# A change to a kernel

A Trainium2 kernel in raw Bass for eight cores. Each change is traced through the code before it is run; then its result is given, and at the end why.

## The inputs

From the reference program:

~~~python
D_MODEL = 1024
BATCH = 4
SEQ = 8192
DEPTH = 1
DEC_BATCH = 32
DEC_SEQ = 4
PAST_LEN = 16384
D_MIX = D_MODEL
D_LRU = D_MIX // 2
N_LRU_BLOCKS = 8
LRU_BLOCK = D_LRU // N_LRU_BLOCKS
CONV_WIDTH = 4
LRU_C = 8.0
D_ATTN = D_MIX - D_LRU
N_HEADS = 8
HEAD_DIM = D_ATTN // N_HEADS
DILATED_PATTERNS = ((128, 1), (512, 4), (2048, 16))
MAX_WINDOW = max(w for w, _ in DILATED_PATTERNS)
Q_BLOCK = 128
D_FF = -(-8 * D_MODEL // (3 * 256)) * 256
D_IN = 2 * D_LRU + 3 * D_ATTN
RMS_EPS = 1e-6
def setup_inputs(seed: int = 0) -> dict:
    key = jax.random.key(seed)
    ks = jax.random.split(key, 24)
    f32 = jnp.float32
    w_buf = min(MAX_WINDOW, PAST_LEN)
    nrm = lambda k, shape, s: jax.random.normal(k, shape, f32) * s
    u_a = jax.random.uniform(ks[10], (DEPTH, D_LRU), f32, minval=0.9, maxval=0.999)
    a_base = u_a ** (1.0 / LRU_C)
    lam = jnp.log(a_base) - jnp.log1p(-a_base)
    return {
        'x_prompt': nrm(ks[0], (BATCH, SEQ, D_MODEL), 1.0),
        'x_sample': nrm(ks[1], (DEC_BATCH, DEC_SEQ, D_MODEL), 1.0),
        'state_conv': nrm(ks[2], (DEPTH, DEC_BATCH, CONV_WIDTH - 1, D_LRU), 1.0),
        'state_lru': nrm(ks[3], (DEPTH, DEC_BATCH, D_LRU), 0.5),
        'cache_k': nrm(ks[4], (DEPTH, DEC_BATCH, w_buf, N_HEADS, HEAD_DIM), 1.0),
        'cache_v': nrm(ks[5], (DEPTH, DEC_BATCH, w_buf, N_HEADS, HEAD_DIM), 1.0),
        'norm_mix': 1.0 + nrm(ks[6], (DEPTH, D_MODEL), 0.01),
        'w_in': nrm(ks[7], (DEPTH, D_MODEL, D_IN), D_MODEL ** -0.5),
        'conv_w': nrm(ks[8], (DEPTH, CONV_WIDTH, D_LRU), CONV_WIDTH ** -0.5),
        'conv_b': nrm(ks[9], (DEPTH, D_LRU), 0.01),
        'lru_w_a': nrm(ks[11], (DEPTH, N_LRU_BLOCKS, LRU_BLOCK, LRU_BLOCK), LRU_BLOCK ** -0.5),
        'lru_b_a': nrm(ks[12], (DEPTH, D_LRU), 0.01),
        'lru_w_x': nrm(ks[13], (DEPTH, N_LRU_BLOCKS, LRU_BLOCK, LRU_BLOCK), LRU_BLOCK ** -0.5),
        'lru_b_x': nrm(ks[14], (DEPTH, D_LRU), 0.01),
        'lru_lambda': lam,
        'out_norm_lru': 1.0 + nrm(ks[15], (DEPTH, D_LRU), 0.01),
        'out_norm_attn': 1.0 + nrm(ks[16], (DEPTH, D_ATTN), 0.01),
        'w_out': nrm(ks[17], (DEPTH, D_MIX, D_MODEL), D_MIX ** -0.5),
        'norm_ffn': 1.0 + nrm(ks[18], (DEPTH, D_MODEL), 0.01),
        'w_gate': nrm(ks[19], (DEPTH, D_MODEL, D_FF), D_MODEL ** -0.5),
        'w_up': nrm(ks[20], (DEPTH, D_MODEL, D_FF), D_MODEL ** -0.5),
        'w_down': nrm(ks[21], (DEPTH, D_FF, D_MODEL), D_FF ** -0.5),
        'norm_final': 1.0 + nrm(ks[22], (D_MODEL,), 0.01),
    }
~~~

## The kernel

This version passes the check below. Parts that the changes do not touch are left out, as marked.

~~~python
from contextlib import ExitStack
import numpy as np
import ml_dtypes
import concourse.bass as bass
import concourse.mybir as mybir
from concourse.bass_utils import run_bass_kernel_spmd
F32 = mybir.dt.float32
BF16 = mybir.dt.bfloat16
AF = mybir.ActivationFunctionType
ALU = mybir.AluOpType
D = 1024
DL = 512
NH = 8
DH = 64
DFF = 2816
NFF = 22
DIN = 2560
TOK = 4096
SUB = 512
HALO = 4096
KVH = 2048
EPS = 1e-6
VW = NH * 65
VR = 4 * 192
SMP = 16
RING = 8
STEP = 88
UNITS = 7
NU = 4 * UNITS
TILES1 = [(0, 0), (1, 0), (1, 1), (2, 1), (2, 2), (3, 2), (3, 3), (4, 3)]
PIECES = [("kv", kc) for kc in range(8)] + [("gq", kc) for kc in range(8)] + [("wo", kc) for kc in range(8)]
# ... lines 32 to 34 left out
    def __init__(self, sem, step, known):
        self.sem = sem
        self.step = step
        self.known = known
        self.seen = {}
    def on(self, *event):
        assert event not in self.seen, event
        self.seen[event] = self.step * (len(self.seen) + 1)
        return self.sem, self.step
    def at(self, *event):
        return self.sem, (1 if self.known is None else self.known[event])
# ... lines 46 to 96 left out
def emit(nc, known):
    def din(name, shape, dt=F32):
        return nc.dram_tensor(name, list(shape), dt, kind="ExternalInput").ap()
    def dout(name, shape, dt=F32):
        return nc.dram_tensor(name, list(shape), dt, kind="ExternalOutput").ap()
    def dscr(name, shape, dt=BF16):
        return nc.dram_tensor(name, list(shape), dt, kind="Internal").ap()
# ... lines 104 to 150 left out
    def sig(name, step=1):
        sigs[name] = Sig(st.enter_context(nc.semaphore(name)), step, known and known[name])
        return sigs[name]
    def slots(name, n):
        return [sig("%s_%d" % (name, i), 16) for i in range(n)]
    with st:
        def sb(name, shape, dt=F32):
            return st.enter_context(nc.sbuf_tensor(name, list(shape), dt))
        psum = st.enter_context(nc.psum_tensor("psum", [128, 4096], F32))
        def bank(b, n=1):
            return psum[:, b * 512:(b + n) * 512]
        def bankb(b):
            return psum[:, b * 512:(b + 1) * 512].bitcast(BF16)
# ... lines 164 to 202 left out
        def view(mem, off, shape, dt=F32):
            n = int(np.prod(shape[1:]))
            size = 4 if dt == F32 else 2
            v = mem[:, off // 2:(off + n * size) // 2]
            if dt == F32:
                v = v.bitcast(F32)
            if len(shape) == 3:
                v = v.rearrange("p (a b) -> p a b", b=shape[2])
            elif len(shape) == 4:
                v = v.rearrange("p (a b c) -> p a b c", b=shape[2], c=shape[3])
            return v
# ... lines 214 to 218 left out
        E = [view(mem_g, 38912 + 2048 * i, [128, 1024], BF16) for i in range(3)]
# ... lines 220 to 242 left out
        ylru = view(mem_q, 12288, [128, 4, SUB], BF16)
        sg = [view(mem_q, 8192 + 2048 * i, [128, SUB]) for i in range(2)]
        u_odd = view(mem_q, 0, [128, 4, SUB + 3])
        mem_x = sb("mem_x", [128, 8192 // 2], BF16)
# ... lines 247 to 294 left out
        dve_gates, act_gates, pe_gates = sig("dve_gates"), sig("act_gates"), sig("pe_gates")
        pe_att, act_att, dve_att = sig("pe_att"), sig("act_att"), sig("dve_att")
        pool_sq = sig("pool_sq")
        pe_mix, act_mix, pool_mix, dve_mix = sig("pe_mix"), sig("act_mix"), sig("pool_mix"), sig("dve_mix")
        pe_ffn, act_ffn, pool_ffn, dve_ffn = sig("pe_ffn"), sig("act_ffn"), sig("pool_ffn"), sig("dve_ffn")
        pe_smp, act_smp, dve_smp = sig("pe_smp"), sig("act_smp"), sig("dve_smp")
        block = st.enter_context(nc.Block())
        def tokens(n):
            return (16, 1, 16) if n == SMP else (128, 4, SUB)
        def P(n):
            return 4 * (n % 2)
        def Q(n):
            return 4 - 4 * (n % 2)
        def u_of(n):
            return u_odd if n < 8 and n % 2 else u_main
        def tmp_of(n, c):
            return halo_t[c] if n < 8 else u_main[:, c, 3:3 + SUB]
        def xslot(n, blk):
            return blk % 2 if n <= 8 else 0
        def window(kind, j):
            return j % 2 + (2 if kind == "v" else 0)
        def gbank(n, i):
            return i % 4 if n < 8 else P(n) + i % 2
        def evac_by_act(n, kind):
            return kind in "ugs" or (kind == "v" and n != SMP)
        def tile_is(i):
            n, k = 8 + i // STEP, i % STEP
            return 0 <= i and k < 86 and not (n == SMP and k < 20)
        def tile_used(i):
            n, k = 8 + i // STEP, i % STEP
            if k < 12:
                return pe_proj.at(n + 1, "ugq"[k // 4], k % 4)
            if k < 16:
                return pe_proj.at(n + 1, "k", k - 12) if n + 1 < 12 else pe_proj.at(n + 1, "w", 0 if n + 1 == SMP else 3)
            if k < 20:
                return pe_proj.at(n + 1, "s", 3) if n + 1 == SMP else pe_proj.at(n + 1, "v", 3)
            if k < 64:
                return pe_ffn.at(n, "gu"[k % 2], (k - 20) // 2)
            return pe_ffn.at(n, "d", k - 64)
        def slot_of(n, k):
            return (STEP * (n - 8) + k) % RING
        def arrived(n, k):
            return ring_in[slot_of(n, k)].at(n, k)
        def sp_setup(sp):
            def one(out, in_):
                sp.dma_start(out=out, in_=in_).then_inc(*const_in.on(len(const_in.seen)))
            def few(out, in_):
                sp.dma_start(out=out, in_=in_, allow_slow_non_contiguous=True).then_inc(*const_in.on(len(const_in.seen)))
# ... lines 343 to 389 left out
        def sp_V(sp, n):
            for i in range(4):
                sp.wait_ge(*v_out[i].at(n))
            if n == 4:
                sp.wait_ge(*pool_w.at(NP1 - 1))
            if n >= 9:
                sp.wait_ge(*pe_att.at(n - 1, "pv", NU - 1))
            row = (n - 4) * SUB
            sp.dma_start(out=Vr[:, n % 5, :], in_=Vscr[row:row + SUB, :].rearrange("(p r) c -> p (r c)", r=4)).then_inc(*vr_in[n % 5].on(n))
# ... lines 399 to 413 left out
        def sp_res(sp, n, blk):
            bs, nb, NT = tokens(n)
            if blk >= 2:
                sp.wait_ge(*dve_mix.at(n, "x1", blk - 2, 1, 0))
            elif n == 8:
                sp.wait_ge(*pe_proj.at(8, "v", 3))
            else:
                sp.wait_ge(*pe_ffn.at(n - 1, "d", 21))
            src = x_smp[0:16, :] if n == SMP else xs[n * SUB + blk:(n + 1) * SUB:4, :]
            sp.dma_start(out=xres[blk % 2][0:bs], in_=src).then_inc(*xres_in[blk % 2].on(n, blk))
        def sp_y(sp, n, blk):
            bs, nb, NT = tokens(n)
            dst = o_ys[0:16, :] if n == SMP else o_y[(n - 8) * SUB + blk:(n - 7) * SUB:4, :]
            sp.wait_ge(*dve_ffn.at(n, "y", blk))
            sp.dma_start(out=dst, in_=y_st[blk % 2][0:bs]).then_inc(*y_out[blk % 2].on(n, blk))
        def sp_AC(sp, n):
# ... lines 430 to 463 left out
        def sp_DB(sp, n):
            if n == 7:
                return
            if n == 8:
                sp.wait_ge(*wd_out.at(NFF - 1))
            for k in range(64, 86):
                sp_tile(sp, n, k)
# ... lines 471 to 510 left out
        def tbank(n, blk):
            return 6 + blk % 2 if n <= 8 else Q(n) + 2
# ... lines 513 to 530 left out
        def pe_groups(pe, n, first, end):
            bs, nb, NT = tokens(n)
            every = groups(n)
            for i in range(first, min(end, len(every))):
                kind, j = every[i]
                pb = gbank(n, i)
                deep = 4 if n < 8 else 2
                if i == 0:
                    pe.wait_ge(*dve_norm.at(n, "xnT", nb - 1))
                if i >= deep:
                    was, wj = every[i - deep]
                    if evac_by_act(n, was):
                        pe.wait_ge(*act_proj.at(n, was, wj))
                    if not evac_by_act(n, was) or (was == "v" and n >= 12):
                        pe.wait_ge(*dve_proj.at(n, was, wj))
                elif 0 < n <= 8:
                    was, wj = groups(n - 1)[len(groups(n - 1)) - 4 + i]
                    pe.wait_ge(*act_proj.at(n - 1, was, wj))
                elif n > 8 and i == 0:
                    pe.wait_ge(*act_att.at(n - 1, "exp", NU - 1))
                if n <= 8:
                    w = wres
                    if i == 0 and n == 0:
                        pe.wait_ge(*dve_setup.at("u", 6))
                        pe.wait_ge(*act_setup.at("u", 7))
                    if n == 4 and i == 4:
                        pe.wait_ge(*pool_w.at(7))
                    if n == 8 and i == 4:
                        pe.wait_ge(*pool_w.at(15))
                else:
                    w = ring
                if kind in "vws":
                    k = 12 if kind == "w" else 16
                    if n > 8 and (kind == "w" or (kind == "v" and j == 0)):
                        for t in range(k, k + 4):
                            pe.wait_ge(*arrived(n - 1, t))
                    k0 = k if n <= 8 else slot_of(n - 1, k)
                    rows = slice(4 * j, 4 * j + 4) if kind == "s" else slice(j * bs, (j + 1) * bs)
                    m_rows = 4 if kind == "s" else bs
                    for kc in range(8):
                        m = pe.matmul(bank(pb)[0:m_rows, :].rearrange("p (c d) -> p c d", c=4), lhsT=xnT[:, kc, rows], rhs=w[:, k0:k0 + 4, kc, :],
                                      start=(kc == 0), stop=(kc == 7))
                else:
                    k = 4 * "ugqk".index(kind) + j
                    if n > 8:
                        pe.wait_ge(*arrived(n - 1, k))
                    k0 = k if n <= 8 else slot_of(n - 1, k)
                    for kc in range(8):
                        m = pe.matmul(bank(pb)[:, 0:NT], lhsT=w[:, k0, kc, :], rhs=xnT[:, kc, 0:NT], start=(kc == 0), stop=(kc == 7))
                m.then_inc(*pe_proj.on(n, kind, j))
        def gate_bank(n, x):
            return (4 if n < 8 else P(n)) + x
        def pe_gate(pe, n, c):
            src = s_ucb[:, c, :] if n == SMP else ucb[c % 2]
            NT = tokens(n)[2]
# ... lines 586 to 599 left out
        def pe_scores(pe, n, g):
            c, u = g // UNITS, g % UNITS
            b0 = P(n - 1)
            if g == 0:
                pe.wait_ge(*dve_proj.at(n, "k", 3))
                if n > 8:
                    pe.wait_ge(*dve_ffn.at(n - 1, "h", NFF - 1))
            else:
                pe.wait_ge(*act_att.at(n, "exp", g - 1))
            for i in range(4):
                for e in range(2):
                    qh = qT[e * 64:e * 64 + 64, c, :]
                    out = bank(b0 + e)[:, i * 128:(i + 1) * 128]
                    if u < 2:
                        kb, qb = TILES1[4 * u + i]
# ... lines 615 to 623 left out
        def pe_values(pe, n, g):
            c, u = g // UNITS, g % UNITS
            b0 = P(n - 1) + 2
            if g == 0:
                for kb in range(5):
# ... lines 629 to 634 left out
            for i in range(4):
                for e in range(2):
                    ob = bank(b0 + e)
                    hs = c * 192 + e * 64
                    ex = E[g % 3][:, e * 512 + i * 128:e * 512 + (i + 1) * 128]
                    if u < 2:
                        kb, qb = TILES1[4 * u + i]
                        m = pe.matmul(ob.rearrange("p (r t) -> p r t", r=4)[:, :, 32 * qb:32 * qb + 32], lhsT=V1[:, (4 * n + kb - 1) % 5, hs:hs + 128],
                                      rhs=ex.rearrange("p (r t) -> p r t", r=4), start=(u == 0 and i == 0), stop=False, skip_group_check=True)
                    else:
                        r, kb = (u - 2, i + 1) if u < 6 else (i, 0)
                        m = pe.matmul(ob[:, r * 128:(r + 1) * 128], lhsT=Vr[:, (n - 4 + kb) % 5, r * VR + hs:r * VR + hs + 128],
                                      rhs=ex, start=False, stop=(u == 6 and i == 3), skip_group_check=True)
            m.then_inc(*pe_att.on(n, "pv", g))
        def pe_ssq(pe, n):
            bs, nb, NT = tokens(n)
            sq = bank(Q(n) + 3)
            pe.wait_ge(*pool_sq.at(n, "l", 3))
            pe.wait_ge(*pool_sq.at(n, "a", 3))
            for blk in range(nb):
                ts = slice(blk * bs, (blk + 1) * bs)
                for z, src in ((0, ysl), (1, ysa)):
                    for c in range(4):
                        m = pe.matmul(sq[0:bs, 2 * blk + z:2 * blk + z + 1], lhsT=src[:, c, ts], rhs=ones_b[:, 0:1], start=(blk == 0 and z == 0 and c == 0),
                                      stop=(blk == nb - 1 and z == 1 and c == 3), skip_group_check=True)
            m.then_inc(*pe_mix.on(n, "ssq"))
        def pe_out(pe, n, blk):
            bs, nb, NT = tokens(n)
            ts = slice(blk * bs, (blk + 1) * bs)
            if blk == 0:
                pe.wait_ge(*dve_gates.at(n, "ylru", 3))
                if n == SMP:
                    pe.wait_ge(*dve_smp.at("head", 7))
                else:
                    pe.wait_ge(*dve_att.at(n, "y", 3, 1))
                if n == 8:
                    pe.wait_ge(*pool_w.at(NP1 - 1))
                    pe.wait_ge(*dve_gates.at(8, "w", 3))
                    pe.wait_ge(*dve_norm.at(9, "xnT", 3))
                else:
                    pe.wait_ge(*dve_ffn.at(n - 1, "add", 1, 3))
            for h in range(2):
                if blk > 0:
                    pe.wait_ge(*dve_mix.at(n, "x1", blk - 1, h, 1))
                for z, y in ((0, ylru), (1, yatt)):
                    for c in range(4):
                        m = pe.matmul(bank(P(n) + 2 * h + z)[0:bs, :], lhsT=y[:, c, ts], rhs=w_out_bf[:, 4 * z + c, h * 512:(h + 1) * 512], start=(c == 0), stop=(c == 3))
                    m.then_inc(*pe_mix.on(n, "out", blk, h, z))
        def pe_T2(pe, n, blk):
            bs, nb, NT = tokens(n)
            pv = bankb(Q(n) + 2)
            pe.wait_ge(*dve_mix.at(n, "xnb", blk))
            if blk > 0:
                pe.wait_ge(*dve_mix.at(n, "x2T", blk - 1))
            for kc in range(8):
                m = pe.transpose(pv[:, kc * 128:kc * 128 + bs], c_xnb[blk % 2][0:bs, kc * 128:(kc + 1) * 128], ident_b[0:bs, 0:bs])
            m.then_inc(*pe_mix.on(n, "xT", blk))
        def pe_AC(pe, n):
            if n == SMP:
                pe_ssq(pe, n)
                pe_out(pe, n, 0)
                pe_T2(pe, n, 0)
                return
            m = n + 1
            pe_groups(pe, m, 0, 2)
            pe_ssq(pe, n)
            pe_out(pe, n, 0)
            pe_groups(pe, m, 2, 4)
            pe_out(pe, n, 1)
            pe_T2(pe, n, 0)
            pe_groups(pe, m, 4, 6)
            pe_out(pe, n, 2)
            pe_T2(pe, n, 1)
            pe_groups(pe, m, 6, 8)
            pe_out(pe, n, 3)
            pe_groups(pe, m, 8, 10)
            pe_T2(pe, n, 2)
            pe_groups(pe, m, 10, 13)
            pe_T2(pe, n, 3)
            pe_groups(pe, m, 13, 99)
        def pe_GU(pe, n):
            NT = tokens(n)[2]
            if n >= 8:
                pe.wait_ge(*dve_mix.at(n, "x2T", tokens(n)[1] - 1))
            for f in range(NFF):
                if n >= 8:
                    b0 = P(n) + 2 * (f % 2)
                    for w, wait in (("g", act_ffn), ("u", dve_ffn)):
                        k = 20 + 2 * f + (w == "u")
                        pe.wait_ge(*arrived(n, k))
                        if f >= 2:
                            (pe.wait_ge(*act_ffn.at(n, "sg", f - 2)) if w == "g" else pe.wait_ge(*dve_ffn.at(n, "h", f - 2)))
                        for kc in range(8):
                            m = pe.matmul(bank(b0 + (w == "u"))[:, 0:NT], lhsT=ring[:, slot_of(n, k), kc, :], rhs=xn2T[:, kc, 0:NT], start=(kc == 0), stop=(kc == 7))
                        m.then_inc(*pe_ffn.on(n, w, f))
                if f in (3, 5, 7, 9) and n + 1 <= SMP:
                    pe_gate(pe, n + 1, (f - 3) // 2)
                if f in (8, 12, 16, 20) and n + 2 <= SMP and (f - 8) // 4 < tokens(n + 2)[1]:
                    pe_T(pe, n + 2, (f - 8) // 4)
        def pe_down(pe, n, j):
            bs, nb, NT = tokens(n)
            i, p, f = j // 2, j // NFF, j % NFF
            k = 64 + i
            if f % 2 == 0:
                pe.wait_ge(*arrived(n, k))
            if p == 0:
                pe.wait_ge(*dve_ffn.at(n, "h", f))
            if j == 0 and n + 1 <= SMP:
                pe.wait_ge(*dve_gates.at(n + 1, "w", 3))
                if n + 2 <= SMP:
                    pe.wait_ge(*dve_norm.at(n + 2, "xnT", tokens(n + 2)[1] - 1))
            wd = ring[:, slot_of(n, k), :, :].rearrange("p a b -> p (a b)")
            for blk in range(nb):
                if j == NFF:
                    pe.wait_ge(*dve_ffn.at(n, "add", 0, blk))
                m = pe.matmul(bank(Q(n) + blk)[0:bs, :], lhsT=hmid[:, f, blk * bs:(blk + 1) * bs], rhs=wd[:, (f % 2) * 512:(f % 2 + 1) * 512],
                              start=(f == 0), stop=(f == NFF - 1))
            if f % 2 == 1:
                m.then_inc(*pe_ffn.on(n, "d", i))
        def lead(g):
            return 12 + 4 * (g // UNITS) + (20 * (g - g // UNITS) + 23) // 24
        def pe_DB(pe, n):
            if n == SMP:
                for j in range(2 * NFF):
                    pe_down(pe, n, j)
                return
            if n + 1 == SMP:
                for q in range(4):
                    for j in range(11 * q, 11 * q + 4):
                        pe_down(pe, n, j)
                    pe_smp_keys(pe, q)
                    for j in range(11 * q + 4, 11 * q + 7):
                        pe_down(pe, n, j)
                    pe_smp_scores(pe, q)
                    for j in range(11 * q + 7, 11 * q + 11):
                        pe_down(pe, n, j)
                    pe_smp_values(pe, q)
                pe.wait_ge(*dve_smp.at("rz"))
                pe.matmul(bank(4)[0:64, 0:128], lhsT=ones_f[64:65, 0:64], rhs=s_rz[64:65, 0:128], start=True, stop=True).then_inc(*pe_smp.on("one"))
                return
            done = 0
            if n >= 8:
                for done in range(4):
                    pe_down(pe, n, done)
                done = 4
            pe_scores(pe, n + 1, 0)
            for g in range(NU):
                if n >= 8:
                    while done < lead(g):
                        pe_down(pe, n, done)
                        done += 1
                if g + 1 < NU:
                    pe_scores(pe, n + 1, g + 1)
                pe_values(pe, n + 1, g)
        def pe_smp_keys(pe, q):
            for j in range(8):
                pe.wait_ge(*ck_in[j].at(q))
                if j > 0:
                    pe.wait_ge(*act_smp.at(q, "kT", j - 1))
                elif q > 0:
                    pe.wait_ge(*act_smp.at(q - 1, "kT", 7))
                else:
                    pe.wait_ge(*dve_ffn.at(15, "h", NFF - 1))
                for c in range(4):
                    m = pe.transpose(bank(6)[:, c * 128:(c + 1) * 128], kc_f[:, j, c * 128:(c + 1) * 128], ident_f[:])
                m.then_inc(*pe_smp.on(q, "kT", j))
        def pe_smp_scores(pe, q):
            pe.wait_ge(*act_smp.at(q, "kT", 7))
            if q > 0:
                pe.wait_ge(*act_smp.at(q - 1, "E", 1))
            else:
                pe.wait_ge(*dve_proj.at(SMP, "k", 3))
            for j in range(8):
                for h in range(NH):
                    c, po, par = h // 2, (h % 2) * 64, h % 2
                    col = (j * 4 + h // 2) * 4
                    pe.matmul(bank(4 + par)[:, col:col + 4], lhsT=KTc[po:po + 64, j, c, :], rhs=qT[po:po + 64, c, q * 4:(q + 1) * 4], start=True, stop=True)
            for h in range(NH):
                c, po, par = h // 2, (h % 2) * 64, h % 2
                col = (32 + h // 2) * 4
                m = pe.matmul(bank(4 + par)[0:4, col:col + 4], lhsT=kT_s[po:po + 64, c, q * 4:(q + 1) * 4], rhs=qT[po:po + 64, c, q * 4:(q + 1) * 4], start=True, stop=True)
            m.then_inc(*pe_smp.on(q, "qk"))
        def pe_smp_values(pe, q):
# ... lines 818 to 831 left out
        def tensor_program(pe):
# ... lines 833 to 849 left out
            pe.wait_ge(*dve_smp.at("lst", 3))
            pe.wait_ge(*dve_ffn.at(SMP, "add", 1, 0))
            for c in range(4):
                cs = slice(c * 128, (c + 1) * 128)
# ... lines 854 to 858 left out
        def act_sq_x(act, n, blk):
            bs, nb, NT = tokens(n)
            act.wait_ge(*xa_in[xslot(n, blk)].at(n, blk))
            if blk >= 2:
                act.wait_ge(*pe_xT.at(n, blk - 2))
                act.wait_ge(*pool_rstd.at(n, "r", blk - 1))
            elif 0 < n <= 9:
                act.wait_ge(*pe_xT.at(n - 1, blk + 2))
                act.wait_ge(*dve_norm.at(n - 1, "xnb", 3))
            elif n > 9:
                act.wait_ge(*pe_mix.at(n - 2, "ssq"))
                act.wait_ge(*dve_norm.at(n - 1, "xnb", 3))
            act.activation(out=xnb[blk % 2][0:bs], in_=xa[xslot(n, blk)][0:bs], func=AF.Square, accum_out=ssq_x[0:bs, blk:blk + 1]).then_inc(*act_ssq.on(n, "ssq", blk))
        def act_groups(act, n, kinds):
            bs, nb, NT = tokens(n)
            every = groups(n)
            for i, (kind, j) in enumerate(every):
# ... lines 876 to 879 left out
                if kind == "u":
                    if n == SMP:
                        act.activation(out=u_s[:, j, :, 3:7], in_=bank(pb)[:, 0:16].rearrange("p (s t) -> p s t", t=4), func=AF.Copy).then_inc(*act_proj.on(n, kind, j))
                        continue
                    if n >= 9:
                        act.wait_ge(*dve_gates.at(n - 1, "bx", 3))
                    elif n >= 2:
                        act.wait_ge(*dve_gates.at(n - 2, "carry"))
                    act.activation(out=u_of(n)[:, j, 3:3 + SUB], in_=bank(pb)[:, 0:SUB], func=AF.Copy).then_inc(*act_proj.on(n, kind, j))
                elif kind == "g":
                    if n == 8:
                        act.wait_ge(*dve_gates.at(7, "carry"))
                    elif j == 0:
                        act.wait_ge(*dve_gates.at(n - 1, "ylru", 3))
                    act.activation(out=gg[:, j, 0:NT], in_=bank(pb)[:, 0:NT], func=AF.Gelu_apprx_tanh).then_inc(*act_proj.on(n, kind, j))
                elif kind == "v":
                    if n > 4:
# ... lines 897 to 900 left out
                    act.activation(out=V1[:, (4 * n + j) % 5, :].rearrange("p (c t d) -> p c t d", t=3, d=64)[:, :, 0::2, :],
                                   in_=bank(pb).rearrange("p (c t d) -> p c t d", t=2, d=64), func=AF.Copy).then_inc(*act_proj.on(n, kind, j))
                elif kind == "s":
                    act.wait_ge(*pool_w.at("ones"))
                    act.activation(out=vN[0:4, j, :].rearrange("p (h d) -> p h d", d=65)[:, :, 0:64],
                                   in_=bank(pb)[0:4, :].rearrange("p (h d) -> p h d", d=64), func=AF.Copy).then_inc(*act_proj.on(n, kind, j))
        def act_ucb(act, n, c):
            act.wait_ge(*dve_gates.at(n, "conv", c))
            if n == SMP:
                act.activation(out=s_ucb[:, c, :], in_=s_uc[:, c, :], func=AF.Copy).then_inc(*act_gates.on(n, "ucb", c))
                return
            if c >= 2:
                act.wait_ge(*pe_gates.at(n, "x", c - 2))
            elif 0 < n <= 8:
                act.wait_ge(*pe_gates.at(n - 1, "x", c + 2))
            elif n > 8:
                act.wait_ge(*dve_att.at(n - 1, "y", 3, 1))
            act.activation(out=ucb[c % 2], in_=wu[:, c, :], func=AF.Copy).then_inc(*act_gates.on(n, "ucb", c))
        def act_tanh(act, n, c):
            NT = tokens(n)[2]
            za, zx = bank(gate_bank(n, 0))[:, 0:NT], bank(gate_bank(n, 1))[:, 0:NT]
            th = s_rr[:, c, :] if n == SMP else thr[:, c, :]
            act.wait_ge(*pe_gates.at(n, "a", c))
            if 0 < n < SMP:
                act.wait_ge(*dve_gates.at(n - 1, "scan", c))
            act.activation(out=th, in_=za, func=AF.Tanh, bias=b_a[:, c:c + 1], scale=0.5).then_inc(*act_gates.on(n, "r", c))
            act.wait_ge(*pe_gates.at(n, "x", c))
            act.activation(out=zx, in_=zx, func=AF.Tanh, bias=b_x[:, c:c + 1], scale=0.5).then_inc(*act_gates.on(n, "i", c))
        def act_decay(act, n, c):
            a = s_rr[:, c, :] if n == SMP else thr[:, c, :]
            t = s_tmp[:, c, :] if n == SMP else tmp_of(n, c)
            act.wait_ge(*act_gates.at(n, "r", c))
            act.activation(out=a, in_=a, func=AF.Exp, scale=cvec[:, c:c + 1], bias=cvec[:, c:c + 1]).then_inc(*act_gates.on(n, "a", c))
            act.wait_ge(*act_gates.at(n, "a", c))
            if 0 < n < 8:
                act.wait_ge(*dve_gates.at(n - 1, "bx", c))
            elif 8 <= n < SMP:
                act.wait_ge(*dve_gates.at(n, "carry"))
            act.activation(out=t, in_=a, func=AF.Square).then_inc(*act_gates.on(n, "sq", c))
        def act_root(act, n, c):
            t = s_tmp[:, c, :] if n == SMP else tmp_of(n, c)
            act.wait_ge(*act_gates.at(n, "sq", c))
            act.activation(out=t, in_=t, func=AF.Sqrt, scale=-0.25, bias=quarter_t[:, 0:1]).then_inc(*act_gates.on(n, "root", c))
        def act_halo(act, n):
            act_ucb(act, n, 0)
            act_sq_x(act, n + 1, 0)
            act_ucb(act, n, 1)
            act_tanh(act, n, 0)
            act_decay(act, n, 0)
            act_sq_x(act, n + 1, 1)
            act_ucb(act, n, 2)
            act_tanh(act, n, 1)
            act_decay(act, n, 1)
            act_sq_x(act, n + 1, 2)
            act_ucb(act, n, 3)
            act_tanh(act, n, 2)
            act_decay(act, n, 2)
            act_sq_x(act, n + 1, 3)
            act_tanh(act, n, 3)
            act_decay(act, n, 3)
            act.preload_act_table_set("sqrt_and_others")
            for c in range(4):
                act_root(act, n, c)
            if n < 7:
                act.preload_act_table_set("exp_and_others")
            else:
                act.preload_act_table_set("gelu_apprx_tanh_and_others")
            act_groups(act, n + 1, groups(n + 1))
        def act_out_y(act, n, blk):
            bs, nb, NT = tokens(n)
            act.wait_ge(*dve_ffn.at(n, "add", 1, blk))
            if blk >= 2:
                act.wait_ge(*y_out[blk % 2].at(n, blk - 2))
            act.activation(out=y_st[blk % 2][0:bs], in_=x1[0:bs, blk, :], func=AF.Square, accum_out=ssq_y[0:bs, blk:blk + 1]).then_inc(*act_ffn.on(n, "ssq", blk))
        def act_sq_m(act, n, blk):
            bs, nb, NT = tokens(n)
            act.wait_ge(*dve_mix.at(n, "x1", blk, 1, 1))
            if blk >= 2:
                act.wait_ge(*pe_mix.at(n, "xT", blk - 2))
            act.activation(out=c_xnb[blk % 2][0:bs], in_=x1[0:bs, blk, :], func=AF.Square, accum_out=ssq_m[0:bs, blk:blk + 1]).then_inc(*act_mix.on(n, "ssq", blk))
        def act_AC(act, n):
            if n == SMP:
                for blk in range(4):
                    act_out_y(act, n - 1, blk)
                act_sq_m(act, n, 0)
                return
            m = n + 1
            old = n > 8
            act.preload_act_table_set("gelu_apprx_tanh_and_others")
            act_groups(act, m, [("u", 0)])
            if old:
                act_out_y(act, n - 1, 0)
            act_groups(act, m, [("u", 1)])
            if old:
                act_out_y(act, n - 1, 1)
            act_groups(act, m, [("u", 2)])
            if old:
                act_out_y(act, n - 1, 2)
            act_sq_m(act, n, 0)
            act_groups(act, m, [("u", 3), ("g", 0)])
            if old:
                act_out_y(act, n - 1, 3)
            act_sq_m(act, n, 1)
            act_groups(act, m, [("g", 1)])
            act_sq_m(act, n, 2)
            act_groups(act, m, [("g", 2), ("g", 3)])
            act_sq_m(act, n, 3)
            act_groups(act, m, [g for g in groups(m) if g[0] in ("v", "s") and evac_by_act(m, g[0])])
        def act_GU(act, n):
            NT = tokens(n)[2]
            act.preload_act_table_set("silu_and_others")
            for f in range(NFF):
                if n >= 8:
                    act.wait_ge(*pe_ffn.at(n, "g", f))
                    if f >= 2:
                        act.wait_ge(*dve_ffn.at(n, "h", f - 2))
                    act.activation(out=sg[f % 2][:, 0:NT], in_=bank(P(n) + 2 * (f % 2))[:, 0:NT], func=AF.Silu).then_inc(*act_ffn.on(n, "sg", f))
                if n + 1 <= SMP:
                    if f in (4, 6, 8, 10):
                        act_tanh(act, n + 1, (f - 4) // 2)
                    if f in (2, 4, 6, 8):
                        act_ucb(act, n + 1, (f - 2) // 2)
                if f in (5, 9, 13, 17) and n + 2 <= SMP and (f - 5) // 4 < tokens(n + 2)[1]:
                    act_sq_x(act, n + 2, (f - 5) // 4)
        def act_heads(act, n, c):
            act.wait_ge(*pe_att.at(n, "pv", UNITS * c + 6))
            if c >= 2:
                act.wait_ge(*dve_att.at(n, "y", c - 2, 1))
            for e in range(2):
                act.activation(out=rden[c % 2][e * 64:e * 64 + 64, :], in_=bank(P(n - 1) + 2 + e)[64 - e * 64:128 - e * 64, :], func=AF.Ln).then_inc(*act_att.on(n, "ln", c, e))
            act.wait_ge(*act_att.at(n, "ln", c, 1))
            act.activation(out=rden[c % 2], in_=rden[c % 2], func=AF.Exp, scale=-1.0).then_inc(*act_att.on(n, "rden", c))
        def act_DB(act, n):
            m = n + 1
            if n == SMP:
                return
            act.preload_act_table_set("natural_log_exp_and_others")
            for c in range(4):
                act_decay(act, m, c)
            act.preload_act_table_set("sqrt_and_others")
            for c in range(4):
                act_root(act, m, c)
            act.preload_act_table_set("natural_log_exp_and_others")
            if m == SMP:
                for q in range(4):
                    act_cache(act, q)
                return
            for g in range(NU):
                act.wait_ge(*pe_att.at(m, "qk", g))
                if g >= 3:
                    act.wait_ge(*pe_att.at(m, "pv", g - 3))
                act.activation(out=E[g % 3], in_=bank(P(n), 2), func=AF.Exp, scale=0.125).then_inc(*act_att.on(m, "exp", g))
                if g % UNITS == 0 and g > 0:
                    act_heads(act, m, g // UNITS - 1)
            act_heads(act, m, 3)
        def act_cache(act, q):
            for j in range(8):
                act.wait_ge(*pe_smp.at(q, "kT", j))
                if q > 0:
                    act.wait_ge(*pe_smp.at(q - 1, "qk"))
                act.activation(out=KTc[:, j, :, :], in_=bank(6).rearrange("p (c k) -> p c k", k=128), func=AF.Copy).then_inc(*act_smp.on(q, "kT", j))
            for par in range(2):
                act.wait_ge(*pe_smp.at(q, "qk"))
                if q > 0:
                    act.wait_ge(*pe_smp.at(q - 1, "pv"))
                act.activation(out=Es[:, par * 144:(par + 1) * 144], in_=bank(4 + par)[:, 0:144], func=AF.Exp, scale=0.125).then_inc(*act_smp.on(q, "E", par))
        @block.scalar
        def scalar_program(act):
            act.preload_act_table_set("natural_log_exp_and_others")
            act.wait_ge(*gmix_in.at(0))
            act.wait_ge(*ust_in.at(7))
            for kc in (1, 3, 5, 7):
                act.activation(out=wres[:, 0:4, kc, :], in_=ust[kc].rearrange("p (c d) -> p c d", c=4), func=AF.Copy, scale=g_mix[:, kc:kc + 1]).then_inc(*act_setup.on("u", kc))
            act.wait_ge(*const_in.at("all"))
            act.activation(out=cvec[:], in_=lam[:], func=AF.Exp, scale=-1.0).then_inc(*act_setup.on("el"))
            act.wait_ge(*act_setup.at("el"))
            act.wait_ge(*dve_setup.at("consts"))
            act.activation(out=cvec[:], in_=cvec[:], func=AF.Ln, bias=one_t[:, 0:1], scale=1.0).then_inc(*act_setup.on("softplus"))
            for blk in range(4):
                act_sq_x(act, 0, blk)
            act.preload_act_table_set("exp_and_others")
            act_groups(act, 0, groups(0))
            act.wait_ge(*dve_setup.at("cvec"))
            for n in range(8):
                act_halo(act, n)
            act_GU(act, 7)
            act_DB(act, 7)
            for n in range(8, SMP + 1):
                act_AC(act, n)
                act_GU(act, n)
                act_DB(act, n)
            act_out_y(act, SMP, 0)
            act.wait_ge(*pe_smp.at("states"))
            act.activation(out=o1[0:12], in_=bank(0)[0:12, :], func=AF.Copy).then_inc(*act_smp.on("o1"))
            act.activation(out=o3[0:3], in_=bank(2)[0:3, :], func=AF.Copy).then_inc(*act_smp.on("o3"))
        def dve_xnb(dve, n, blk):
            bs, nb, NT = tokens(n)
            dve.wait_ge(*pool_rstd.at(n, "r", blk))
            dve.tensor_scalar(out=xnb[blk % 2][0:bs], in0=xa[xslot(n, blk)][0:bs], scalar1=rstd_x[0:bs, blk:blk + 1], scalar2=None, op0=ALU.mult).then_inc(*dve_norm.on(n, "xnb", blk))
        def dve_xnT(dve, n, blk):
            bs, nb, NT = tokens(n)
            dve.wait_ge(*pe_xT.at(n, blk))
            if blk == 0 and n > 0:
                last = groups(n - 1)[-1]
                dve.wait_ge(*pe_proj.at(n - 1, *last))
            dve.tensor_copy(out=xnT[:, :, blk * bs:(blk + 1) * bs],
                            in_=bankb(tbank(n, blk)).rearrange("p (k t) -> p k t", t=128)[:, :, 0:bs]).then_inc(*dve_norm.on(n, "xnT", blk))
        def dve_groups(dve, n, kinds):
            bs, nb, NT = tokens(n)
            every = groups(n)
            for i, (kind, j) in enumerate(every):
                if (kind, j) not in kinds:
                    continue
                pb = gbank(n, i)
                if kind == "q":
                    dve.wait_ge(*pe_proj.at(n, kind, j))
                    if n == SMP:
# ... lines 1118 to 1162 left out
        def dve_carry(dve, n):
            dve.wait_ge(*dve_gates.at(n, "conv", 3))
            dve.tensor_copy(out=u_of(n + 1)[:, :, 0:3], in_=u_of(n)[:, :, SUB:SUB + 3]).then_inc(*dve_gates.on(n, "carry"))
        def dve_w(dve, n, c):
            NT = tokens(n)[2]
            w = s_uc[:, c, :] if n == SMP else wu[:, c, :]
            dve.wait_ge(*act_gates.at(n, "i", c))
            dve.scalar_tensor_tensor(out=w, in0=bank(gate_bank(n, 1))[:, 0:NT], scalar=1.0, in1=w, op0=ALU.add, op1=ALU.mult).then_inc(*dve_gates.on(n, "w", c))
# ... lines 1171 to 1218 left out
        def dve_add(dve, n, p):
            bs, nb, NT = tokens(n)
            dve.wait_ge(*pe_ffn.at(n, "d", 11 * p + 10))
            for blk in range(nb):
                xh = x1[0:bs, blk, p * 512:(p + 1) * 512]
                dve.tensor_tensor(out=xh, in0=bank(Q(n) + blk)[0:bs, :], in1=xh, op=ALU.add).then_inc(*dve_ffn.on(n, "add", p, blk))
        def dve_y(dve, n, blk):
            bs, nb, NT = tokens(n)
            dve.wait_ge(*pool_ffn.at(n, "r", blk))
            dve.scalar_tensor_tensor(out=y_st[blk % 2][0:bs], in0=x1[0:bs, blk, :], scalar=rstd_y[0:bs, blk:blk + 1], in1=gfin[0:bs],
                                     op0=ALU.mult, op1=ALU.mult).then_inc(*dve_ffn.on(n, "y", blk))
        def dve_ms(dve, n):
            bs, nb, NT = tokens(n)
            dve.wait_ge(*pe_mix.at(n, "ssq"))
            if n > 8:
                dve.wait_ge(*dve_mix.at(n - 1, "x1", 3, 1, 1))
            dve.tensor_scalar(out=ms_mix[0:bs, 0:2 * nb], in0=bank(Q(n) + 3)[0:bs, 0:2 * nb], scalar1=1.0 / DL, scalar2=EPS, op0=ALU.mult, op1=ALU.add).then_inc(*dve_mix.on(n, "ms"))
        def dve_x1(dve, n, blk):
            bs, nb, NT = tokens(n)
            if blk == 0:
                dve.wait_ge(*pool_mix.at(n, "r2"))
            if n > 8 and blk < 4:
                dve.wait_ge(*dve_ffn.at(n - 1, "y", blk if n < SMP else 3))
            dve.wait_ge(*xres_in[blk % 2].at(n, blk))
            for h in range(2):
                hs = slice(h * 512, (h + 1) * 512)
                dve.wait_ge(*pe_mix.at(n, "out", blk, h, 0))
                dve.scalar_tensor_tensor(out=x1[0:bs, blk, hs], in0=bank(P(n) + 2 * h)[0:bs, :], scalar=rstd_mix[0:bs, 2 * blk:2 * blk + 1], in1=xres[blk % 2][0:bs, hs],
                                         op0=ALU.mult, op1=ALU.add).then_inc(*dve_mix.on(n, "x1", blk, h, 0))
                dve.wait_ge(*pe_mix.at(n, "out", blk, h, 1))
                dve.wait_ge(*dve_mix.at(n, "x1", blk, h, 0))
                dve.scalar_tensor_tensor(out=x1[0:bs, blk, hs], in0=bank(P(n) + 2 * h + 1)[0:bs, :], scalar=rstd_mix[0:bs, 2 * blk + 1:2 * blk + 2], in1=x1[0:bs, blk, hs],
                                         op0=ALU.mult, op1=ALU.add).then_inc(*dve_mix.on(n, "x1", blk, h, 1))
        def dve_xnb2(dve, n, blk):
            bs, nb, NT = tokens(n)
            dve.wait_ge(*pool_mix.at(n, "r3", blk))
            dve.tensor_scalar(out=c_xnb[blk % 2][0:bs], in0=x1[0:bs, blk, :], scalar1=rstd_m[0:bs, blk:blk + 1], scalar2=None, op0=ALU.mult).then_inc(*dve_mix.on(n, "xnb", blk))
        def dve_x2T(dve, n, blk):
            bs, nb, NT = tokens(n)
            dve.wait_ge(*pe_mix.at(n, "xT", blk))
            dve.tensor_copy(out=xn2T[:, :, blk * bs:(blk + 1) * bs],
                            in_=bankb(Q(n) + 2).rearrange("p (k t) -> p k t", t=128)[:, :, 0:bs]).then_inc(*dve_mix.on(n, "x2T", blk))
        def dve_AC(dve, n):
            if n > 8:
                dve_add(dve, n - 1, 1)
            dve_ms(dve, n)
            if n == SMP:
                for blk in range(4):
                    dve_y(dve, n - 1, blk)
                dve_x1(dve, n, 0)
                dve_xnb2(dve, n, 0)
                dve_x2T(dve, n, 0)
                return
            m = n + 1
            old = n > 8
            if old:
                dve_y(dve, n - 1, 0)
            dve_x1(dve, n, 0)
            if old:
                dve_y(dve, n - 1, 1)
            dve_xnb2(dve, n, 0)
            dve_x1(dve, n, 1)
            dve_x2T(dve, n, 0)
            if old:
                dve_y(dve, n - 1, 2)
            dve_xnb2(dve, n, 1)
            dve_x1(dve, n, 2)
            dve_x2T(dve, n, 1)
            if old:
                dve_y(dve, n - 1, 3)
            dve_xnb2(dve, n, 2)
            dve_x1(dve, n, 3)
            dve_groups(dve, m, [("q", 0), ("q", 1)])
            dve_xnb2(dve, n, 3)
            dve_x2T(dve, n, 2)
            dve_groups(dve, m, [("q", 2), ("q", 3), ("k", 0)])
            dve_x2T(dve, n, 3)
            dve_groups(dve, m, [g for g in groups(m) if g[0] in "kwv" and g != ("k", 0)])
        def dve_GU(dve, n):
            NT = tokens(n)[2]
            for f in range(NFF):
                if n >= 8:
                    b0 = P(n) + 2 * (f % 2)
                    dve.wait_ge(*act_ffn.at(n, "sg", f))
                    dve.wait_ge(*pe_ffn.at(n, "u", f))
                    dve.tensor_tensor(out=hmid[:, f, 0:NT], in0=sg[f % 2][:, 0:NT], in1=bank(b0 + 1)[:, 0:NT], op=ALU.mult).then_inc(*dve_ffn.on(n, "h", f))
                if n + 1 <= SMP:
                    if f in (4, 6, 8, 10):
                        dve_w(dve, n + 1, (f - 4) // 2)
                    if f in (0, 2, 4, 6):
                        dve_conv(dve, n + 1, f // 2)
                    if f == 7 and n + 1 < SMP:
                        dve_carry(dve, n + 1)
                if n + 2 <= SMP:
                    if f in (6, 10, 14, 18) and (f - 6) // 4 < tokens(n + 2)[1]:
                        dve_xnb(dve, n + 2, (f - 6) // 4)
                    if f in (9, 13, 17, 21) and (f - 9) // 4 < tokens(n + 2)[1]:
                        dve_xnT(dve, n + 2, (f - 9) // 4)
        def dve_heads(dve, n, c):
            dve.wait_ge(*act_att.at(n, "rden", c))
            for e in range(2):
                po = slice(e * 64, e * 64 + 64)
                dve.tensor_tensor(out=yatt[po, c, :], in0=bank(P(n - 1) + 2 + e)[po, :], in1=rden[c % 2][po, :], op=ALU.mult).then_inc(*dve_att.on(n, "y", c, e))
        def dve_mask(dve, n, g):
            u = g % UNITS
            dve.wait_ge(*act_att.at(n, "exp", g))
            if u < 2:
                e4 = E[g % 3].rearrange("p (a q) -> p a q", q=256)
                m = dve.tensor_tensor(out=e4, in0=e4, in1=m1[:, :].unsqueeze(1).to_broadcast([128, 4, 256]), op=ALU.mult)
            elif u < 6:
                e2 = E[g % 3].rearrange("p (a q) -> p a q", q=512)
                m = dve.tensor_tensor(out=e2, in0=e2, in1=mxa[:, :].unsqueeze(1).to_broadcast([128, 2, 512]), op=ALU.mult)
            else:
                e8 = E[g % 3].rearrange("p (a q) -> p a q", q=128)
                m = dve.tensor_tensor(out=e8, in0=e8, in1=mxf[:, :].unsqueeze(1).to_broadcast([128, 8, 128]), op=ALU.mult)
            m.then_inc(*dve_att.on(n, "mask", g))
        def dve_DB(dve, n):
            m = n + 1
            if n == SMP:
                dve_add(dve, n, 0)
                return
            if m == SMP:
                for c in range(4):
                    dve_scan(dve, m, c)
                for q in range(4):
                    dve_smp_q(dve, q)
                    if q == 1:
                        dve_add(dve, n, 0)
                dve_smp_end(dve)
                return
            dve_scan(dve, m, 0)
            for g in range(NU):
                dve_mask(dve, m, g)
                if g in (2, 4, 9):
                    dve_scan(dve, m, (2, 4, 9).index(g) + 1)
                if g % UNITS == 0 and g > 0:
                    dve_heads(dve, m, g // UNITS - 1)
                if n >= 8 and lead(g) < NFF <= lead(g + 1):
                    dve_add(dve, n, 0)
            dve_heads(dve, m, 3)
        def dve_smp_q(dve, q):
            for j in range(8):
                dve.wait_ge(*cvv_in[j].at(q))
                if q > 0:
                    dve.wait_ge(*pe_smp.at(q - 1, "pv"))
                dve.tensor_copy(out=vcs[:, j, :].rearrange("p (h d) -> p h d", d=65)[:, :, 0:64],
                                in_=vc_f[:, j, :].rearrange("p (h d) -> p h d", d=64)).then_inc(*dve_smp.on(q, "vc", j))
            for par in range(2):
                dve.wait_ge(*act_smp.at(q, "E", par))
                for j in range(9):
                    np_ = 4 if j == 8 else 128
                    o0 = par * 144 + j * 16
                    m = dve.tensor_tensor(out=Es[0:np_, o0:o0 + 16].rearrange("p (h q) -> p h q", q=4),
                                          in0=Es[0:np_, o0:o0 + 16].rearrange("p (h q) -> p h q", q=4),
                                          in1=msmp[0:np_, j * 4:(j + 1) * 4].unsqueeze(1).to_broadcast([np_, 4, 4]), op=ALU.mult)
                m.then_inc(*dve_smp.on(q, "E", par))
        def dve_smp_end(dve):
            dve.wait_ge(*pe_smp.at(3, "pv"))
# ... lines 1377 to 1429 left out
        def pool_x(pool, n, blk):
            bs = tokens(n)[0]
            pool.wait_ge(*act_ssq.at(n, "ssq", blk))
            if n > 0 and blk == 0:
                pool.wait_ge(*dve_norm.at(n - 1, "xnb", 3))
            r = rstd_x[0:bs, blk:blk + 1]
            pool.tensor_scalar(out=r, in0=ssq_x[0:bs, blk:blk + 1], scalar1=1.0 / D, scalar2=EPS, op0=ALU.mult, op1=ALU.add).then_inc(*pool_rstd.on(n, "ms", blk))
            pool.wait_ge(*pool_rstd.at(n, "ms", blk))
            pool.tensor_tensor(out=r, in0=r, in1=mhalf[0:bs, 0:1], op=ALU.pow).then_inc(*pool_rstd.on(n, "r", blk))
        def pool_y(pool, n, blk):
            bs = tokens(n)[0]
            r = rstd_y[0:bs, blk:blk + 1]
            pool.wait_ge(*act_ffn.at(n, "ssq", blk))
            pool.tensor_scalar(out=r, in0=ssq_y[0:bs, blk:blk + 1], scalar1=1.0 / D, scalar2=EPS, op0=ALU.mult, op1=ALU.add).then_inc(*pool_ffn.on(n, "ms", blk))
            pool.wait_ge(*pool_ffn.at(n, "ms", blk))
            pool.tensor_tensor(out=r, in0=r, in1=mhalf[0:bs, 0:1], op=ALU.pow).then_inc(*pool_ffn.on(n, "r", blk))
        def pool_m(pool, n, blk):
            bs = tokens(n)[0]
            r = rstd_m[0:bs, blk:blk + 1]
            pool.wait_ge(*act_mix.at(n, "ssq", blk))
            pool.tensor_scalar(out=r, in0=ssq_m[0:bs, blk:blk + 1], scalar1=1.0 / D, scalar2=EPS, op0=ALU.mult, op1=ALU.add).then_inc(*pool_mix.on(n, "ms", blk))
            pool.wait_ge(*pool_mix.at(n, "ms", blk))
            pool.tensor_tensor(out=r, in0=r, in1=mhalf[0:bs, 0:1], op=ALU.pow).then_inc(*pool_mix.on(n, "r3", blk))
# ... lines 1453 to 1533 left out
        def pool_GU(pool, n):
            if n + 2 <= SMP:
                for blk in range(tokens(n + 2)[1]):
                    pool_x(pool, n + 2, blk)
        def pool_DB(pool, n):
# ... lines 1539 to 1541 left out
            NT = tokens(m)[2]
# ... lines 1543 to 1615 left out
def build_nc():
    counts = emit(bass.Bass("TRN2", target_bir_lowering=False), None)
    nc = bass.Bass("TRN2", target_bir_lowering=False)
    emit(nc, counts)
    return nc
_NC_CACHE = {}
def kernel(**inputs):
# ... lines 1623 to 1658 left out
    R = res.results
# ... lines 1660 to 1686 left out
~~~

## The check

Each version is built for the chip and then run in the instruction-level simulator with its race detector on. The run must end, and the outputs must be finite and agree with the reference within bounds. A version can fail by a data race, a semaphore race, a deadlock, NaN or inf, wrong values, a read of memory that it has not written, or a refusal by the build. The simulator fills memory that was never written with NaN and refuses most reads of bytes that still belong to an earlier tile.

## Change 1, to the kernel above

~~~diff
--- before.py
+++ after.py
@@ -712,18 +712,24 @@
             pe_groups(pe, m, 10, 13)
             pe_T2(pe, n, 3)
             pe_groups(pe, m, 13, 99)
+        def ffn_bank(n, f):
+            return (P(n), P(n) + 2)[f % 2] if f < 12 else (P(n), P(n) + 2, Q(n))[f % 3]
+        def ffn_was(f):
+            return f - 2 if f < 14 else f - 3
         def pe_GU(pe, n):
             NT = tokens(n)[2]
             if n >= 8:
                 pe.wait_ge(*dve_mix.at(n, "x2T", tokens(n)[1] - 1))
             for f in range(NFF):
                 if n >= 8:
-                    b0 = P(n) + 2 * (f % 2)
+                    b0 = ffn_bank(n, f)
                     for w, wait in (("g", act_ffn), ("u", dve_ffn)):
                         k = 20 + 2 * f + (w == "u")
                         pe.wait_ge(*arrived(n, k))
                         if f >= 2:
-                            (pe.wait_ge(*act_ffn.at(n, "sg", f - 2)) if w == "g" else pe.wait_ge(*dve_ffn.at(n, "h", f - 2)))
+                            (pe.wait_ge(*act_ffn.at(n, "sg", ffn_was(f))) if w == "g" else pe.wait_ge(*dve_ffn.at(n, "h", ffn_was(f))))
+                        if f == 14 and n + 1 <= SMP:
+                            pe.wait_ge(*dve_gates.at(n + 1, "w", 3))
                         for kc in range(8):
                             m = pe.matmul(bank(b0 + (w == "u"))[:, 0:NT], lhsT=ring[:, slot_of(n, k), kc, :], rhs=xn2T[:, kc, 0:NT], start=(kc == 0), stop=(kc == 7))
                         m.then_inc(*pe_ffn.on(n, w, f))
@@ -1014,7 +1020,7 @@
                     act.wait_ge(*pe_ffn.at(n, "g", f))
                     if f >= 2:
                         act.wait_ge(*dve_ffn.at(n, "h", f - 2))
-                    act.activation(out=sg[f % 2][:, 0:NT], in_=bank(P(n) + 2 * (f % 2))[:, 0:NT], func=AF.Silu).then_inc(*act_ffn.on(n, "sg", f))
+                    act.activation(out=sg[f % 2][:, 0:NT], in_=bank(ffn_bank(n, f))[:, 0:NT], func=AF.Silu).then_inc(*act_ffn.on(n, "sg", f))
                 if n + 1 <= SMP:
                     if f in (4, 6, 8, 10):
                         act_tanh(act, n + 1, (f - 4) // 2)
@@ -1022,6 +1028,16 @@
                         act_ucb(act, n + 1, (f - 2) // 2)
                 if f in (5, 9, 13, 17) and n + 2 <= SMP and (f - 5) // 4 < tokens(n + 2)[1]:
                     act_sq_x(act, n + 2, (f - 5) // 4)
+                if f == 11 and n + 1 <= SMP:
+                    act.preload_act_table_set("exp_and_others")
+                    for c in range(4):
+                        act_decay(act, n + 1, c)
+                    act.preload_act_table_set("silu_and_others")
+                if f == 16 and n + 1 <= SMP:
+                    act.preload_act_table_set("sqrt_and_others")
+                    for c in range(4):
+                        act_root(act, n + 1, c)
+                    act.preload_act_table_set("silu_and_others")
         def act_heads(act, n, c):
             act.wait_ge(*pe_att.at(n, "pv", UNITS * c + 6))
             if c >= 2:
@@ -1034,12 +1050,6 @@
             m = n + 1
             if n == SMP:
                 return
-            act.preload_act_table_set("natural_log_exp_and_others")
-            for c in range(4):
-                act_decay(act, m, c)
-            act.preload_act_table_set("sqrt_and_others")
-            for c in range(4):
-                act_root(act, m, c)
             act.preload_act_table_set("natural_log_exp_and_others")
             if m == SMP:
                 for q in range(4):
@@ -1298,7 +1308,7 @@
             NT = tokens(n)[2]
             for f in range(NFF):
                 if n >= 8:
-                    b0 = P(n) + 2 * (f % 2)
+                    b0 = ffn_bank(n, f)
                     dve.wait_ge(*act_ffn.at(n, "sg", f))
                     dve.wait_ge(*pe_ffn.at(n, "u", f))
                     dve.tensor_tensor(out=hmid[:, f, 0:NT], in0=sg[f % 2][:, 0:NT], in1=bank(b0 + 1)[:, 0:NT], op=ALU.mult).then_inc(*dve_ffn.on(n, "h", f))
~~~

### Trace

1. The diff, hunk by hunk.
- New `ffn_bank(n, f)`: P, P+2 alternating for f < 12; P, P+2, Q in rotation from f = 12. New `ffn_was(f)`: f-2 below 14, then f-3.
- `pe_GU`: `b0` comes from `ffn_bank`; the reuse waits take `ffn_was(f)`; an added wait on `dve_gates` "w" 3 of n+1 at f = 14.
- `act_GU`: Silu reads `bank(ffn_bank(n, f))`; four `act_decay` after f = 11 and four `act_root` after f = 16 are added, with table preloads around them.
- `act_DB`: the decays, the roots and two preloads are removed.
- `dve_GU`: `b0` comes from `ffn_bank`, so `hmid` is built from `bank(b0 + 1)`.

2. Do the three engines name the same banks? PE, ACT and DVE all call `ffn_bank(n, f)`, gate in b0 and up in b0+1. For n = 14, P = 0 and Q = 4. Then f = 0 is 0, f = 1 is 2, f = 11 is 2, f = 12 is 0, f = 13 is 2, f = 14 is 4, f = 15 is 0, f = 16 is 2, f = 17 is 4, f = 20 is 4, f = 21 is 0. They agree.

3. Does each trip wait for the previous user of its bank? f = 12 waits for 10 (bank 0), 13 for 11 (bank 2), 15 for 12 (bank 0), 16 for 13 (bank 2), 17 for 14 (bank 4), 20 for 17 (bank 4), 21 for 18 (bank 0). These are right. At f = 14 the wait on 11 names another bank, so the added wait must carry Q.

4. Who held Q and Q+1 before f = 14? `gate_bank(n + 1, x)` is P(n+1)+x, which equals Q(n)+x. Their last readers are `act_tanh` for c = 3 and `dve_w` for c = 3. `dve_w` waits for "i" 3, which ACT issues after "r" 3; the Trainium skill's PSUM page states that the ScalarE and VectorE queues are strict FIFO. The added wait on "w" 3 therefore covers both readers. `pe_T` of n+2 writes Q(n)+2 through `tbank`, a different bank.

5. Can that wait deadlock? DVE issues "w" 3 at its f = 10, after sg 10. ACT issues tanh 3 at f = 10, after `pe_gate` 3, which PE issues after f = 9. Nothing there needs PE's f = 14. At n = 16 the wait is skipped by `n + 1 <= SMP`; the earlier bank 4 work there precedes `pe_out`, which waits on `dve_smp` "head" 7. The body of `dve_smp_end` is left out, so its last bank 4 reader is not shown.

6. Do the moved decays find their inputs? After ACT's f = 11 all four "r" are issued (f = 4, 6, 8, 10), and `act_decay` waits on them. It overwrites `u_main[:, c, 3:3 + SUB]` only after `dve_gates` "carry" of the same n, which DVE issues at f = 7 after conv 3. DVE's f = 7 needs sg 7, already issued. For n+1 = 16 the target is `s_tmp`, whose placement is left out. In `act_GU(7)` the same calls run for tile 8, and carry(8) comes from `dve_GU(7)`. No cycle appears.

7. Tables: `exp_and_others` precedes the Exp, `sqrt_and_others` the Sqrt, `silu_and_others` returns before the next Silu, and `natural_log_exp_and_others` still opens the attention exponentials. `act_root` waits for "sq". The removed block's waits all moved inside the same functions.

8. Who uses Q after the loop? `pe_down` writes `bank(Q(n) + blk)` with start at f = 0. Before the change, up to tile 15, Q last held gates and "w" 3 sufficed. Now f = 20 leaves its gate product in Q, read by sg 20 on ACT, and its up product in Q+1, read by h 20 on DVE. Does `pe_down` at j = 0 wait for those? Its waits are `arrived(n, 64)`, `dve_ffn` "h" 0, and, if n+1 <= SMP, "w" 3 and the last "xnT" of n+2.

9. Take n = 8 to 13. The last "xnT" is blk 3, issued in `dve_GU` at f = 21 after h 21. On a FIFO engine its completion follows h 20, and h 20 waited for sg 20. These tiles are covered by that line, though it was written for another purpose.

10. Take n = 14. Now n+2 = 16 has nb = 1, so the wait is on "xnT" blk 0, issued at DVE's f = 9. That comes long before h 20. PE's own last trip, f = 21, waits on ACT and DVE only for sg 18 and h 18. Then `pe_DB(14)` runs `pe_down` j = 0: h 0 is met, "w" 3 of tile 15 came at f = 10, and `arrived(14, 64)` follows a DMA whose slot was freed by `tile_used` of k = 56, that is `pe_ffn` "g" 18. The body of `sp_tile` is left out, but the printed release is a PE event, and no printed wait carries sg 20 or h 20.

11. So PE writes bank 4 (blk 0) with nothing ordering it after ACT's Silu of f = 20 reading bank 4, and bank 5 (blk 1) with nothing ordering it after DVE's h 20 reading bank 5. The sixteen matmuls of f = 21 in between give time, not order. In that interval ACT has only to run late for `start=True` to overwrite the product.

12. n = 15 has the same hole: n+2 exceeds SMP, so beside `arrived` only h 0 and "w" 3 of tile 16 are awaited. n = 16 has no "w" 3 wait either, only `arrived` and h 0, and `pe_down` j = 0 writes rows 0:16 of Q while sg 20 reads that bank. Waiting for "h" f with p = 0 reaches 20 only at j = 20, too late.

13. `pe_scores` at g = 0 waits for "h" 21 before writing P(n), so the attention banks stay safe at n = 14.

14. Weighing: bank rotation inside the loop, the gates' handover and the moved activations close on printed lines. The handover from FFN trip 20 to the down projection does not close for tiles 14, 15 and 16. The race is in the ordering on every schedule, and the Trainium skill's PSUM page makes concurrent use of one bank by two engines an error. The forecast is a data race on PSUM, met first at tile 14.

Verdict before the run: it fails with a data race (chance of passing: 5 in 100).

### Result

The version failed with a data race.

~~~text
PsumBankConflict: PSUM bank conflict (core 0): PE WRITE(psum) and the earlier Activation READ(psum) both use PSUM bank 4, partitions 0-31, and nothing orders them: the earlier instruction is Activation instruction #1084 and engine PE is only synchronized with Activation instructions through #1082.
Prior Instruction I-20579 : ACT Activation out=[dt.float32@mem_q_set+2048:[[4096, 128], [1, 512]]] in=[dt.float32@psum_set+2048:[[4096, 128], [1, 512]], 0, 1, 0] func=ActivationFunctionType.Silu  update:S[act_ffn]++1
Current Instruction I-14343 :  PE Matmult out=[dt.float32@psum_set+2048:[[4096, 128], [1, 512]]] in=[dt.bfloat16@mem_r_set:[[8192, 128], [1, 512]], dt.bfloat16@mem_g_set+8192:[[23552, 128], [1, 128]]] start_tensor_calc=True stop_tensor_calc=False tile_size=(128, 128) tile_position=(0, 0) 
~~~

## Trying a fix

Steps 8 to 11 found it, at tile 14: Activation #1084 is `sg` 20, the Silu reading bank 4; PE is synchronized only through #1082, `sg` 18. The Matmult is `pe_down` j = 0. Awaiting `h` 20 there covers both Q readers, in tiles 15 and 16 too.

~~~diff
--- before.py
+++ after.py
@@ -750,4 +750,6 @@
                 if n + 2 <= SMP:
                     pe.wait_ge(*dve_norm.at(n + 2, "xnT", tokens(n + 2)[1] - 1))
+            if j == 0:
+                pe.wait_ge(*dve_ffn.at(n, "h", NFF - 2))
             wd = ring[:, slot_of(n, k), :, :].rearrange("p a b -> p (a b)")
             for blk in range(nb):
~~~

DVE waits for `sg` 20 before it issues `h` 20, so the new wait orders the first down matmuls after both the Silu and the product. Both inputs of trip 20 precede it on PE, so no cycle appears. The remaining risk is a fault that this one hid: the earlier decays and roots of tile 16 write `s_tmp`, whose placement is left out. The printed waits make a pass likely. Chance of passing: 86 in 100.

The patched version passed the check.

The run confirms that the `h` 20 wait orders every reader of trip 20 before the first down matmuls; the patched version was not run on a chip. It cures the fault and keeps the whole change. It orders slightly more than the banks need: blk 0, the only block of tile 16, needs `sg` 20 alone, yet waits for `h` 20. For tiles 8 to 13 the last `xnT` wait already covered it.

## Why change 1 failed

The rule is the PSUM page's: two engines must not use one bank and quadrant at once, so something must order them. Before the change, `b0` stayed in P and P+2, so up to tile 15 Q and Q+1 last held the gates and the wait for `w` 3 covered their readers. A chip is exposed too: the page says that a collision raises an error and spoils reads. The overlap itself was not run there.

The trace in hindsight. Steps 8, 10 and 11 decided the case and hold. Step 9 recounts correctly: blk 3 of tile n+2 falls at DVE's f = 21, after `h` 21.

Step 11's second pair, bank 5 against `h` 20, and step 12's tiles 15 and 16 were not reported in the failing run; the patched version closes them with a wait that applies to every n. Steps 5, 6 and 10 left bodies unseen (`dve_smp_end`, `s_tmp`'s place, `sp_tile`); the pass removes those doubts for the check only.

To carry over. When a loop's bank rotation gains another phase's banks, check that phase's first write for a wait on the loop's last reader of them, separately for the last tiles, where a wait that covered it by chance points earlier or is absent.
